# A change to a kernel

A Trainium2 kernel in raw Bass. Each change is traced through the code before it is run; then its result is given, and at the end why.

## The inputs

From the reference program:

~~~python
D_MODEL = 1024
BATCH = 1
SEQ = 256
DEPTH = 2
N_A_LAYERS = DEPTH // 2
N_B_LAYERS = DEPTH - N_A_LAYERS
CONV_WIDTH = 3
FFN_HIDDEN = -(-8 * D_MODEL // (3 * 256)) * 256
N_HEADS = 16
N_KV_GROUPS = 4
HEADS_PER_GROUP = N_HEADS // N_KV_GROUPS
HEAD_DIM = 64
L_CMP = 32
D_CMP = 16
L_SLC = 64
N_SEL = 16
WINDOW = 512
CMP_HIDDEN = 256
Q_BLOCK = 64
N_KV_SETS = 6
RMS_EPS = 1e-5
NEG_INF = -1e30
FORCE_BONUS = 1e4
DEPTH_2 = 1
ATTN_WIDTH = D_MODEL // 2
ATTN_HEAD_DIM = 64
N_ATTN_HEADS = ATTN_WIDTH // ATTN_HEAD_DIM
MLSTM_WIDTH = D_MODEL - ATTN_WIDTH
N_MLSTM_HEADS = 4
MLSTM_HEAD_DIM = MLSTM_WIDTH // N_MLSTM_HEADS
MLSTM_CHUNK = 64
CONV_WIDTH_2 = 4
DILATED_PATTERNS = ((128, 1), (512, 4), (2048, 16))
ATTN_BLOCK = 128
ATTN_SCALE = ATTN_HEAD_DIM ** -0.5
D_FF = ((8 * D_MODEL // 3 + 255) // 256) * 256
N_MOD = 6
RMS_EPS_2 = 1e-6
IN_COLS = sum(IN_SPLITS)
_drawn_inputs = setup_inputs
def setup_inputs(seed=0):
    out = dict(first_inputs(seed))
    for name, value in second_inputs(seed + 1).items():
        if name != "x":
            out[name + "_2"] = value
    return out
def setup_inputs(seed=0):
    import zlib
    import numpy as np
    out = dict(_drawn_inputs(seed))
    spreads = {}
    factors = {'kv_norm': 7.14,
     'cmp_pe_k': 8.0,
     'cmp_pe_v': 8.0,
     'b_norm': 8.0,
     'f_norm': 2.959,
     'g_mix_2': 4.337,
     'b_conv_2': 64.0,
     'b_igate_2': 200.0,
     'q_norm_g_2': 8.0,
     'k_norm_g_2': 8.0,
     'mlstm_norm_g_2': 19.65,
     'g_ffn_2': 4.078}
    for name, (base, spread) in spreads.items():
        noise = np.random.default_rng([zlib.crc32(name.encode()), seed]).standard_normal(out[name].shape)
        drawn = base * np.exp(spread * noise) if base else spread * noise
        out[name] = __import__('jax').numpy.asarray(drawn.astype(out[name].dtype))
    for name, factor in factors.items():
        out[name] = (out[name] * factor).astype(out[name].dtype)
    return out
~~~

## The kernel

This version passes the check below. Parts that the changes do not touch are left out, as marked.

~~~python
from contextlib import ExitStack
import concourse.bass as bass
from concourse import mybir
F32 = mybir.dt.float32
F32R = mybir.dt.float32r
ALU = mybir.AluOpType
ACT = mybir.ActivationFunctionType
AX_X = mybir.AxisListType.X
P = 128
T = 256
TT = T // P
D = 1024
KT = D // P
FFN = 2816
FT = FFN // P
NH, NG = 16, 4
HD = 64
NH2 = 8
NM = 4
# ... lines 20 to 30 left out
CV, BG, AO = 0, 8, 12
# ... lines 32 to 36 left out
MX = F1 + FT
MO = MX + 14
F2 = MO + 4
GTOTAL = F2 + FT
FFNS = (F0, F1, F2)
MX_COLS = (0, 2, 1, 3, 4, 6, 5, 7, 10, 8, 11, 9, 12, 13)
# ... lines 43 to 64 left out
CHUNKS, CHUNK_OF = plan_chunks()
def layer_kernel(nc, t, out, last_stage=7):
    ctx = ExitStack()
    def sb(name, shape, dt=F32, on=ctx):
        return on.enter_context(nc.sbuf_tensor(name, shape, dt))
    def sem(name):
        return ctx.enter_context(nc.semaphore(name))
    g_raw = sb("g_raw", [P, 2, KT, 512])
    g_hi = sb("g_hi", [P, 2, KT, 256], F32R)
    g_lo = sb("g_lo", [P, 2, KT, 256], F32R)
    xres = sb("xres", [P, KT, T])
    opa_hi = sb("opa_hi", [P, KT, T], F32R)
    opa_lo = sb("opa_lo", [P, KT, T], F32R)
# ... lines 78 to 87 left out
    csil = sb("csil", [P, KT])
# ... lines 89 to 92 left out
    qg_raw = sb("qg_raw", [P, KT, 48], on=over_q)
    qg_hi = sb("qg_hi", [P, KT, 48], F32R, on=over_q)
    qg_lo = sb("qg_lo", [P, KT, 48], F32R, on=over_q)
    over_q.close()
    over_q = ExitStack()
    gain_sq = sb("gain_sq", [P, KT, P], on=over_q)
# ... lines 99 to 113 stand in the diff
    lstm_mask = sb("lstm_mask", [P, 384])
    sel4 = sb("sel4", [NM, NM, P])
    small = sb("small", [P, 64])
    cfac = sb("cfac", [P, TT, NH])
    over = ExitStack()
    ada_acc = sb("ada_acc", [P, 6 * D], on=over)
    ada_raw = sb("ada_raw", [P, 2, 2, 512], on=over)
    over.close()
    over = ExitStack()
    qk_a = sb("qk_a", [P, KT, T], on=over)
    v_a = sb("v_a", [P, TT, 512], on=over)
    qk_m = sb("qk_m", [P, KT, T], on=over)
# ... lines 126 to 133 stand in the diff
    opb_lo = sb("opb_lo", [P, KT, T], F32R, on=over_b)
    d_raw = sb("d_raw", [P, 2, 2, D], on=over_b)
    d_hi = sb("d_hi", [P, 2, D], F32R, on=over_b)
    d_lo = sb("d_lo", [P, 2, D], F32R, on=over_b)
    over_b.close()
    over_b = ExitStack()
# ... lines 140 to 163 left out
    rows = sb("rows", [NM, 7, T], on=over_b)
# ... lines 165 to 169 left out
    l_sq = sb("l_sq", [P, NM, T], on=over_b)
    l_out = sb("l_out", [P, NM, T], on=over_b)
    mix = sb("mix", [P, NM, T], on=over_b)
# ... lines 173 to 178 stand in the diff
    ada_loaded = [sem("ada_loaded0"), sem("ada_loaded1")]
    w2_loaded, pad_made, kc_zeroed = sem("w2_loaded"), sem("pad_made"), sem("kc_zeroed")
    stored = sem("stored")
    consts = sem("consts")
    g_hi_made, g_lo_made = sem("g_hi_made"), sem("g_lo_made")
    d_hi_made, d_lo_made = sem("d_hi_made"), sem("d_lo_made")
    side_hi, side_lo = sem("side_hi"), sem("side_lo")
    g_done, g_evac = sem("g_done"), sem("g_evac")
    d_done, tail_done = sem("d_done"), sem("tail_done")
    opa_hi_made, opa_made = sem("opa_hi_made"), sem("opa_made")
    opb_hi_made, opb_made = sem("opb_hi_made"), sem("opb_made")
    csil_made = sem("csil_made")
    ada_added, ada_summed, mod_made = sem("ada_added"), sem("ada_summed"), sem("mod_made")
# ... lines 192 to 216 left out
    ls_done, ls_made, num_done, lsq_made = sem("ls_done"), sem("ls_made"), sem("num_done"), sem("lsq_made")
    den_done, den_sq, lss_done, lms_made = sem("den_done"), sem("den_sq"), sem("lss_done"), sem("lms_made")
# ... lines 219 to 225 stand in the diff
        return ap.rearrange("p k (two n) -> p k two n", two=2)
    def pair(bank, n=T):
# ... lines 228 to 230 left out
    def gbank(g):
        return 4 + g % 4
# ... lines 233 to 236 left out
    def par_col(name, i=0, n=1):
        return par[:, ROWS[name] + i:ROWS[name] + i + n]
    def raw_step(g):
        c = CHUNK_OF[g]
        return raw_cols(c % 2, g % 2, CHUNKS[c][0] == "pair")
    def raw_cols(slot, half, paired):
        if paired:
            return halves(g_raw[:, slot, :, :])[:, :, :, half * P:(half + 1) * P]
        return g_raw[:, slot, :, half * 256:(half + 1) * 256]
    def part_view(parts, g, paired):
        return halves(parts[:, g % 2, :, :]) if paired else parts[:, g % 2, :, :]
# ... lines 248 to 267 left out
    PT_NSA = 3 * NH // 2
    def c4(ap):
        return ap.rearrange("p (x n) -> p x n", n=16)
    A_FILL = {"n0": 0, "n1": 1, "n2": 2, "attn": 3, "n5": 4, "mix": 5, "n6": 6}
# ... lines 272 to 278 stand in the diff
            eng.wait_ge(res_added, {2: 0, 4: 4, 5: 8, 7: 12}[n] + j + 1)
    Y_BASE = {5: 0, 6: 8}
    glimit = {1: F0, 2: KV, 3: F1, 4: MX, 5: MO, 6: F2, 7: GTOTAL}[last_stage]
    climit = CHUNK_OF[glimit - 1] + 1
    def released(eng, c):
# ... lines 284 to 286 left out
        if kind == "cmp":
            eng.wait_ge(cmp_hid_done, g + 1)
        else:
            eng.wait_ge(g_hi_made, g + 2)
            eng.wait_ge(g_lo_made, g + 2)
# ... lines 292 to 295 left out
        for first, n, w in ((BG, 4, t["a_w_in"][0]), (AO, 4, t["a_w_out"][0]), (KV, 6, t["w_kv"]),
                            (QG, 4, t["b_w_qg"][0]), (WO, 4, t["b_w_o"][0]),
                            (MX, 14, t["w_in_2"][0]), (MO, 4, t["w_out_2"][0])):
# ... lines 299 to 308 left out
    def by_tile(w):
        return w.rearrange("(k p) n -> p k n", p=P)
    block = ctx.enter_context(nc.Block())
    @block.sync
    def _(sp):
# ... lines 314 to 317 left out
        def load_g(c):
# ... lines 319 to 326 left out
            wa, wb, ca, cb = weight_of(g)
# ... lines 328 to 330 left out
            if MX <= g < MO:
                for i in range(2):
                    col = 256 * MX_COLS[g - MX + i]
# ... lines 334 to 339 left out
        def load_d(f, c, slot):
            src = down_weight(f).rearrange("(c j p) n -> p c j n", j=2, p=P)
            sp.dma_start(d_raw[:, slot:slot + 1, :, :], src[:, bass.ds(c, 1), :, :]).then_inc(d_loaded[slot], 16)
        def load_ffn(f):
            c0, g0, d0, dc0 = CHUNK_OF[FFNS[f]], FFNS[f], FT * f, FT // 2 * f
            for c in range(3):
                load_g(c0 + c)
                if c == 0 and f > 0:
                    sp.wait_ge(g_done, (WO if f == 1 else MO) + 1)
                if dc0 + c >= 2:
                    sp.wait_ge(d_hi_made, 2 * (dc0 + c - 1))
                    sp.wait_ge(d_lo_made, 2 * (dc0 + c - 1))
                load_d(f, c, (dc0 + c) % 2)
            wa, wb = ffn_weights(f)
            with sp.Fori(0, 4) as i:
                for r in range(2):
                    sp.wait_ge(g_hi_made, i * 4 + (g0 + 4 + 2 * r))
                    sp.wait_ge(g_lo_made, i * 4 + (g0 + 4 + 2 * r))
                    load_pair((c0 + 3 + r) % 2, wa, wb, i * 512 + 256 * (3 + r), i * 512 + 256 * (3 + r))
                    sp.wait_ge(d_hi_made, i * 4 + (d0 + 4 + 2 * r))
                    sp.wait_ge(d_lo_made, i * 4 + (d0 + 4 + 2 * r))
                    load_d(f, i * 2 + (3 + r), (dc0 + 3 + r) % 2)
# ... lines 362 to 373 stand in the diff
            if g in FFNS:
                load_ffn(FFNS.index(g))
                c += FT // 2
            else:
# ... lines 378 to 381 left out
                if g == KV + 4:
                    sp.wait_ge(d_done, FT)
                    for w in range(2):
                        sp.dma_start(w2_k[:, :, w, :], t["cmp_w2_k"].rearrange("(a p) n -> p a n", p=P)).then_inc(w2_loaded, 16)
                    sp.dma_start(w2_v[:, :, :], t["cmp_w2_v"].rearrange("(a p) n -> p a n", p=P)).then_inc(w2_loaded, 16)
        for j in range(4):
            piece_ready(sp, last_stage, j)
            sp.dma_start(out[:, 2 * j:2 * j + 2, :], xres[:, 2 * j:2 * j + 2, :]).then_inc(stored, 16)
        sp.wait_ge(stored, 64)
    @block.gpsimd
    def _(pool):
        made = [0]
        def const(ins):
            made[0] += 1
            ins.then_inc(consts, 1)
            pool.wait_ge(consts, made[0])
        const(pool.memset(ident[:, :], 0.0))
        const(pool.affine_select(out=ident[:, :], in_=ident[:, :], compare_op=ALU.not_equal, fill=1.0,
                                 base=0, pattern=[[-1, P]], channel_multiplier=1))
# ... lines 401 to 406 left out
        def load_ada(first, last):
            for m in range(first, last):
                n, k = m // 4, m % 4 * 2
                if m >= 2:
                    pool.wait_ge(ada_added, 2 * (m - 1))
                pool.dma_start(ada_raw[:, m % 2, :, :],
                               w_ada[:, k:k + 2, n * 512:(n + 1) * 512]).then_inc(ada_loaded[m % 2], 16)
# ... lines 414 to 416 left out
        for a, lo, w in ((1, 0, 256), (0, 256, 128)):
# ... lines 418 to 423 left out
        const(pool.iota(cd, pattern=[[-P, TT], [16, 16]], base=0, channel_multiplier=-1,
                        allow_small_or_imprecise_dtypes=True))
        const(pool.tensor_scalar(cd, cd, 15.5, None, ALU.add))
        const(pool.affine_select(out=cd, in_=cd, compare_op=ALU.is_ge, fill=NEG, base=-31,
                                 pattern=[[P, TT], [-16, 16]], channel_multiplier=1))
# ... lines 429 to 432 left out
        const(pool.affine_select(out=any_vis[:, 0:1], in_=any_vis[:, 0:1], compare_op=ALU.is_ge, fill=0.0,
                                 base=-31, pattern=[[0, 1]], channel_multiplier=1))
        const(pool.memset(blk16, 1.0))
        const(pool.affine_select(out=blk16, in_=blk16, compare_op=ALU.is_ge, fill=0.0, base=0,
                                 pattern=[[-16, 8]], channel_multiplier=1))
        const(pool.affine_select(out=blk16, in_=blk16, compare_op=ALU.is_ge, fill=0.0, base=15,
                                 pattern=[[16, 8]], channel_multiplier=-1))
        const(pool.memset(lstm_mask[:, :], 0.0))
        for lo, w in ((0, 256), (256, 128)):
# ... lines 442 to 451 stand in the diff
            for h in range(NH):
                if h >= 2:
                    pool.wait_ge(shifted, h - 1)
                pool.tensor_scalar(bias_h[:, h % 2, :], dist[:, :], SLOPES[h], None, ALU.mult).then_inc(bias_made, 1)
        if last_stage >= 5:
            for k in range(KT):
# ... lines 458 to 471 stand in the diff
                                     pattern=[[1, 256]], channel_multiplier=-1))
            pool.wait_ge(comb_done, 2)
            const(pool.tensor_tensor(dil_count[:, :], dil_count[:, :], dil_mask[:, :], ALU.add))
            for a, lo, w in ((1, 0, 256), (0, 256, 128)):
                v = dil_count[:, lo:lo + w]
                const(pool.affine_select(out=v, in_=v, compare_op=ALU.is_ge, fill=0.0, base=P * a,
                                         pattern=[[-1, w]], channel_multiplier=1))
            const(pool.tensor_scalar(dil_mask[:, :], dil_count[:, :], 0.5, NEG, ALU.is_lt, ALU.mult))
            assert made[0] == c_dil
    @block.scalar
    def _(act):
        def split_g(g):
# ... lines 484 to 493 stand in the diff
            act.activation(part_view(g_hi, g, paired), raw_step(g), ACT.Copy).then_inc(g_hi_made, 1)
        def gained_hi(n, j, buf, signal, gain, first=0):
            piece_ready(act, n, j)
            for k in (2 * j, 2 * j + 1):
                act.activation(buf[:, k, :], xres[:, k, :], ACT.Identity, scale=par_col(gain, first + k)).then_inc(signal, 1)
        def squares(n, j):
            piece_ready(act, n, j)
            act.activation(ybuf[:, 2 * j:2 * j + 2, :], xres[:, 2 * j:2 * j + 2, :], ACT.Square).then_inc(sq_made, 1)
# ... lines 502 to 505 left out
        def product_and_gained(first, n, buf, signal, gain, gain_first):
            for s in range(5):
                if s < 4:
                    act.wait_ge(g_done, first + s + 1)
# ... lines 510 to 530 left out
        def ffn(f):
            g0, d0, c0, dc0 = FFNS[f], FT * f, CHUNK_OF[FFNS[f]], FT // 2 * f
            def step(i, r, tail=False, first=False, ahead=False):
                s4 = i * 4
                g = gu[:, r % 2, 0, :]
                if f < 2:
                    act.wait_ge(gu_made, s4 + (d0 + r + 1))
                    act.activation(g, g, ACT.Silu).then_inc(silu_made, 1)
                else:
                    act.wait_ge(g_done, s4 + (g0 + r + 1))
                    act.activation(g, ps[:, gbank(g0 + r), 0:T], ACT.Silu).then_inc(silu_made, 1)
                if not tail and not ahead:
                    c = c0 + (r + 2) // 2
                    act.wait_ge(g_loaded[c % 2], i * 32 + 32 * (c // 2 + 1))
                    act.wait_ge(g_done, s4 + (g0 + r + 1))
                    act.activation(part_view(g_hi, g0 + r, True), raw_cols(c % 2, r % 2, True),
                                   ACT.Copy).then_inc(g_hi_made, 1)
                act.wait_ge(hid_made, s4 + (d0 + r + 1))
                if not first or d0 + r >= 2:
                    act.wait_ge(d_done, s4 + (d0 + r - 1))
                act.activation(hid_hi[:, r % 2, :], gu[:, r % 2, 1, :], ACT.Copy).then_inc(hid_hi_made, 1)
                c = dc0 + r // 2
                free = None if first and d0 + r < 2 else s4 + (d0 + r - 1)
                split_d(r % 2, c % 2, i * 16 + 16 * (c // 2 + 1), free, r % 2)
                if tail:
                    split_g(g0 + 20 + r + 2)
# ... lines 557 to 595 stand in the diff
            act.activation(opb_hi[:, 2 * s:2 * s + 2, :], ybuf[:, 2 * s:2 * s + 2, :], ACT.Copy).then_inc(opb_hi_made, 1)
        product_and_gained(AO, 1, opa_hi, opa_hi_made, "f_norm", 0)
# ... lines 598 to 831 left out
    def _(dve):
# ... lines 833 to 837 left out
        def split_g(g):
            if g >= glimit:
                return
            paired = CHUNKS[CHUNK_OF[g]][0] == "pair"
            dve.wait_ge(g_hi_made, g + 1)
            dve.tensor_tensor(part_view(g_lo, g, paired), raw_step(g), part_view(g_hi, g, paired).bitcast(F32),
                              ALU.subtract).then_inc(g_lo_made, 1)
        def add_squares(n, pieces=(1, 2, 3)):
            for j in pieces:
                dve.wait_ge(sq_made, 4 * norm_index(n) + j + 1)
                ins = dve.tensor_tensor(ybuf[:, 0:2, :], ybuf[:, 0:2, :], ybuf[:, 2 * j:2 * j + 2, :], ALU.add)
# ... lines 849 to 852 left out
        def norm_parts(scale, fills):
            for hi, lo, hi_signal, hi0, lo_signal, gain, bias in fills:
# ... lines 855 to 859 left out
                for k in range(KT):
# ... lines 861 to 864 left out
                    if bias is None:
                        ins = dve.tensor_tensor(lo[:, k, :], ybuf[:, k, :], h, ALU.subtract)
                    else:
                        ins = dve.scalar_tensor_tensor(out=lo[:, k, :], in0=ybuf[:, k, :], scalar=mod_col(bias + k),
                                                       in1=h, op0=ALU.add, op1=ALU.subtract)
                    ins.then_inc(lo_signal, 1)
        def gained_lo(j, hi, lo, hi_signal, hi0, lo_signal, gain, first=0):
            for k in (2 * j, 2 * j + 1):
                dve.wait_ge(hi_signal, hi0 + k + 1)
                dve.scalar_tensor_tensor(out=lo[:, k, :], in0=xres[:, k, :], scalar=par_col(gain, first + k),
                                         in1=hi[:, k, :].bitcast(F32), op0=ALU.mult,
                                         op1=ALU.subtract).then_inc(lo_signal, 1)
# ... lines 877 to 881 left out
        def split_d(dslot, slot, n, j):
            dve.wait_ge(d_hi_made, n)
            dve.tensor_tensor(d_lo[:, dslot, :], d_raw[:, slot, j, :], d_hi[:, dslot, :].bitcast(F32),
                              ALU.subtract).then_inc(d_lo_made, 1)
        def ada_pair(f, i, q):
            m0 = 24 * f + q
            dve.wait_ge(ada_loaded[q % 2], i * 32 + 16 * (m0 // 2 + 1))
            acc = ada_acc[:, bass.ds(i * 512 + 3072 * f, 512)]
            for half in range(2):
                k, raw = 2 * q + half, ada_raw[:, q % 2, half, :]
                if k == 0:
                    ins = dve.tensor_scalar(acc, raw, csil[:, 0:1], None, ALU.mult)
                else:
                    dve.wait_ge(ada_added, i * 8 + 48 * f + k)
                    ins = dve.scalar_tensor_tensor(out=acc, in0=raw, scalar=csil[:, k:k + 1], in1=acc,
# ... lines 897 to 903 stand in the diff
                                     in1=par_col("g_ffn_2" if half else "g_mix_2", 0, 8),
                                     op0=ALU.add, op1=ALU.mult).then_inc(mod_made, 1)
        def ffn(f, norm, fill=None, gain=None, bias=None, follow=None):
            g0, d0, c0, dc0 = FFNS[f], FT * f, CHUNK_OF[FFNS[f]], FT // 2 * f
            def step(i, r, tail=False, ahead=False):
                s4 = i * 4
                g, u = gu[:, r % 2, 0, :], gu[:, r % 2, 1, :]
                if f < 2:
                    dve.wait_ge(g_done, s4 + (g0 + r + 1))
                    dve.tensor_tensor(gu[:, r % 2, :, :], pair(gbank(g0 + r)),
                                      rstd[:, :].unsqueeze(1).to_broadcast([P, 2, T]), ALU.mult).then_inc(gu_made, 1)
                    dve.wait_ge(gu_made, s4 + (d0 + r + 1))
                    dve.wait_ge(silu_made, s4 + (d0 + r + 1))
                    dve.tensor_tensor(u, g, u, ALU.mult).then_inc(hid_made, 1)
                else:
                    dve.wait_ge(silu_made, s4 + (d0 + r + 1))
                    dve.tensor_tensor(u, g, ps[:, gbank(g0 + r), T:2 * T], ALU.mult).then_inc(hid_made, 1)
                if not tail and not ahead:
                    c = c0 + (r + 2) // 2
                    dve.wait_ge(g_hi_made, s4 + (g0 + r + 3))
                    dve.tensor_tensor(part_view(g_lo, g0 + r, True), raw_cols(c % 2, r % 2, True),
                                      part_view(g_hi, g0 + r, True).bitcast(F32), ALU.subtract).then_inc(g_lo_made, 1)
                dve.wait_ge(hid_hi_made, s4 + (d0 + r + 1))
                dve.tensor_tensor(hid_lo[:, r % 2, :], u, hid_hi[:, r % 2, :].bitcast(F32),
                                  ALU.subtract).then_inc(hid_lo_made, 1)
                c = dc0 + r // 2
# ... lines 930 to 937 stand in the diff
                invert_rms(norm)
# ... lines 939 to 942 left out
            if f == 0:
                dve.wait_ge(csil_made, 1)
            if f == 1:
                dve.wait_ge(mod_made, 1)
# ... lines 947 to 953 stand in the diff
            for r in range(2):
                step(5, r, tail=True)
            for j in range(4):
# ... lines 957 to 966 left out
                for k in (2 * j, 2 * j + 1):
                    ins = dve.scalar_tensor_tensor(out=xres[:, k, :], in0=pair(j)[:, k % 2, :], scalar=mod_col(40 + k),
                                                   in1=xres[:, k, :], op0=ALU.mult, op1=ALU.add)
                ins.then_inc(res_added, 1)
            if follow:
                follow(3)
        def evac(ins, g):
# ... lines 974 to 987 stand in the diff
            z, u = zpad[:, i % 2, :], ybuf[:, i, :]
            evac(dve.tensor_tensor(z[:, 4:T + 4], ps[:, gbank(g), T:2 * T], gu[:, i % 2, 0, :], ALU.mult), g)
            own(dve.tensor_tensor(z[:, 4:T + 4], z[:, 4:T + 4], r_sq, ALU.mult))
            own(dve.tensor_scalar(u, z[:, 2:T + 2], par_col("a_conv", i), None, ALU.mult))
# ... lines 992 to 1010 stand in the diff
                if s < 4:
                    dve.wait_ge(g_done, first + s + 1)
                    x = xres[:, 2 * s:2 * s + 2, :]
                    evac(dve.tensor_tensor(x, pair(gbank(first + s)), x, ALU.add), first + s)
# ... lines 1015 to 1025 left out
        if last_stage >= 3:
# ... lines 1027 to 1040 left out
            for s in range(6):
# ... lines 1042 to 1066 left out
                if s == 0:
                    dve.wait_ge(kv_copied, 1)
# ... lines 1069 to 1074 stand in the diff
                evac(dve.scalar_tensor_tensor(out=q_t[:, 2 * s:2 * s + 2, :], in0=pair(gbank(g)), scalar=HD ** -0.5,
                                              in1=r_both, op0=ALU.mult, op1=ALU.mult), g)
# ... lines 1077 to 1088 left out
            dve.wait_ge(consts, c_block1)
# ... lines 1090 to 1137 left out
            for j in range(NH // 2 + 2):
# ... lines 1139 to 1143 left out
                if j >= 2:
                    dve.wait_ge(opa_hi_made, 8 * A_FILL["attn"] + j - 1)
                    dve.tensor_tensor(opa_lo[:, j - 2, :], ps[:, 7, 0:T],
                                      opa_hi[:, j - 2, :].bitcast(F32), ALU.subtract).then_inc(opa_made, 1)
# ... lines 1148 to 1150 left out
        if last_stage >= 5:
            total = gu[:, 1, :, :]
            for j in range(1, 4):
                dve.wait_ge(sq_made, 4 * 4 + j + 1)
                ins = dve.tensor_tensor(total, ybuf[:, 0:2, :] if j == 1 else total, ybuf[:, 2 * j:2 * j + 2, :], ALU.add)
                if j < 3:
                    own(ins)
                else:
                    ins.then_inc(sq_added, 1)
# ... lines 1160 to 1162 left out
            dve.scalar_tensor_tensor(out=r_next, in0=rstd[:, :], scalar=1e-6 * D, in1=ps[:, 0, T:2 * T],
                                     op0=ALU.mult, op1=ALU.add).then_inc(ms_made, 1)
# ... lines 1165 to 1171 stand in the diff
                evac(dve.tensor_copy(qk_a[:, 2 * b:2 * b + 2, :], pair(gbank(g))), g)
            def scale_residual(s):
                for k in (2 * s, 2 * s + 1):
                    ins = dve.scalar_tensor_tensor(out=xres[:, k, :], in0=xres[:, k, :],
                                                   scalar=par_col("final_norm", k), in1=rstd[:, :],
                                                   op0=ALU.mult, op1=ALU.mult)
                ins.then_inc(res_added, 1)
            def scale_heads(s):
                dve.wait_ge(qk_root, s + (3 if s < 2 else 5))
                for k in (2 * MX_COLS[s], 2 * MX_COLS[s] + 1):
                    ins = dve.scalar_tensor_tensor(out=qk_a[:, k, :], in0=qk_a[:, k, :],
                                                   scalar=q_gain if k < 4 else par_col("k_norm_g_2"),
                                                   in1=ybuf[:, k, :], op0=ALU.mult, op1=ALU.mult)
                ins.then_inc(qk_made, 1)
# ... lines 1186 to 1222 left out
            def conv(n):
                for w in (1, 2, 3):
                    for a in range(2):
# ... lines 1226 to 1230 left out
                        ins = dve.scalar_tensor_tensor(out=qk_m[:, i, :], in0=zpad[:, a, 1 + w:T + 1 + w],
                                                       scalar=par_col("w_conv_2", 8 * w + i), in1=qk_m[:, i, :],
                                                       op0=ALU.mult, op1=ALU.add)
                        if w < 3:
                            links[0] += 1
                            ins.then_inc(dve_own, 1)
                ins.then_inc(conv_made, 1)
# ... lines 1238 to 1248 left out
            own(dve.reciprocal(rstd[:, :], rstd[:, :]))
            split_g(MX + 2)
# ... lines 1251 to 1273 stand in the diff
            split_g(MX + 8)
            dve.wait_ge(a_turned, 1)
            dve.wait_ge(emt_made, 1)
            dve.tensor_copy(a_col[:, :, :], ps[:, 2, 256:264].rearrange("p (a n) -> p a n", a=TT)).then_inc(a_made, 1)
# ... lines 1278 to 1299 left out
        if last_stage >= 6:
# ... lines 1301 to 1332 left out
            for s in range(4):
                dve.wait_ge(g_done, MO + s + 1)
                for a in range(2):
                    k = 2 * s + a
                    ins = dve.scalar_tensor_tensor(out=xres[:, k, :], in0=pair(gbank(MO + s))[:, a, :],
# ... lines 1338 to 1347 left out
    def _(pe):
        def g_step(g, hi, lo, ready, tokens_out=False, waited=False, ks=range(KT), first_half=None):
            slot = g % 2
            b = gbank(g)
            if not waited and ks[0] == 0:
                pe.wait_ge(g_hi_made, g + 1)
                pe.wait_ge(g_lo_made, g + 1)
                if g >= 4:
                    g_free(g - 4)
            for k in ks:
                ready(k)
                if first_half is not None:
                    hi, lo = first_half if k < 4 else (opa_hi, opa_lo)
                for a in range(2):
                    for n, (w, x) in enumerate(((g_hi, hi), (g_hi, lo), (g_lo, hi))):
                        wt, xt = w[:, slot, k, :], x[:, k, :]
                        st = dict(start=(k == 0 and a == 0 and n == 0), stop=(k == KT - 1 and n == 2),
                                  skip_group_check=True)
                        if tokens_out:
                            mm = pe.matmul(pair(b)[:, a, :], xt[:, a * P:(a + 1) * P], wt, **st)
                        else:
                            mm = pe.matmul(pair(b)[:, a, :], wt[:, a * P:(a + 1) * P], xt, **st)
            if ks[-1] == KT - 1:
                mm.then_inc(g_done, 1)
        def g_free(g):
            for f, first in enumerate(FFNS):
                if first <= g < first + FT:
                    pe.wait_ge(hid_made, FT * f + g - first + 1)
# ... lines 1376 to 1380 left out
        def no_wait(k):
            pass
        def filled(signal, before, per=1):
            return lambda k: pe.wait_ge(signal, before + k // per + 1)
        def a_filled(fill):
            return filled(opa_made, 8 * A_FILL[fill])
        def sum_squares(n):
# ... lines 1388 to 1390 left out
                    pe.wait_ge(sq_made, 4 * norm_index(n) + 4)
                mm = pe.matmul(ps[:, 0, 0:T], ones[:, :], ybuf[:, k, :], start=(k == 0), stop=(k == (7 if n == 6 else 1)))
# ... lines 1393 to 1399 stand in the diff
        def both_squares():
            pe.wait_ge(consts, c_gain)
            for k in range(KT):
# ... lines 1403 to 1411 left out
        def ffn(f, norm, hi, lo, ready):
            g0, d0 = FFNS[f], FT * f
# ... lines 1414 to 1416 left out
            g_step(g0 + 1, hi, lo, no_wait)
# ... lines 1418 to 1431 left out
            def both(i, r, s):
                pe.wait_ge(g_hi_made, i * 4 + (g0 + r + 3))
                pe.wait_ge(g_lo_made, i * 4 + (g0 + r + 3))
# ... lines 1435 to 1438 left out
                g_step(g0 + r + 2, hi, lo, no_wait, waited=True)
# ... lines 1440 to 1443 left out
                for r in range(4):
                    both(i, r, None)
# ... lines 1446 to 1453 stand in the diff
            g_step(BG + s, opa_hi, opa_lo, no_wait)
        for s in range(4):
            g_step(AO + s, opb_hi, opb_lo, filled(opb_made, 0, 2))
        if last_stage >= 2:
            ffn(0, 1, opa_hi, opa_lo, a_filled("n1"))
        if last_stage >= 3:
            for s in range(6):
                g_step(KV + s, opa_hi, opa_lo, a_filled("n2") if s == 0 else no_wait, tokens_out=s in (3, 5))
# ... lines 1462 to 1468 left out
            def cmp_hidden(w):
                c = CHUNKS.index(("cmp", w))
                pe.wait_ge(b_cmp_made, 2 * w + 2)
                pe.wait_ge(g_loaded[c % 2], 32 * (c // 2 + 1))
# ... lines 1473 to 1558 left out
            for j in range(NH // 2 + 1):
# ... lines 1560 to 1563 left out
                if j < NH // 2:
                    turn(j)
            for s in range(4):
                g_step(WO + s, opa_hi, opa_lo, a_filled("attn") if s == 0 else no_wait)
# ... lines 1568 to 1574 stand in the diff
                for a, lo, w in ((1, 0, 256), (0, 256, 128)):
                    for i, r in ((0, 4), (1, 16)):
# ... lines 1577 to 1587 stand in the diff
                if s == 1:
# ... lines 1589 to 1594 left out
            def dil_scores(p):
# ... lines 1596 to 1601 left out
                else:
                    pe.wait_ge(shifted, NH + 2 * p)
# ... lines 1604 to 1610 left out
            def dil_turn(p):
# ... lines 1612 to 1618 left out
                for e in range(2):
                    pe.wait_ge(scaled, NH + 2 * p + e + 1)
# ... lines 1621 to 1636 left out
            def cast_args(heads):
                for m in heads:
# ... lines 1639 to 1651 stand in the diff
                    pe.wait_ge(rows_made, 1)
                    for m in range(NM):
                        mm = pe.matmul(ps[32 * m:32 * m + 32, 2, 0:T], sel4[:, m, 0:32], rows[:, 6, :], start=True, stop=True)
                    mm.then_inc(emt_cast, 1)
                    for a in range(TT):
# ... lines 1657 to 1662 stand in the diff
                    dil_turn(0)
                if s == 8:
                    pe.wait_ge(shifted, NH + 4)
# ... lines 1666 to 1738 left out
def kernel(**inputs):
# ... lines 1740 to 1743 left out
    laid = {name: np.ascontiguousarray(value) for name, value in inputs.items()}
    packed = []
    for name in ROWS:
        a = laid.pop(name)
        if name in ("q_norm_g_2", "k_norm_g_2"):
            a = np.concatenate([a, a], axis=-1)
        packed.append(feature_rows(a))
    laid["params"] = np.concatenate(packed, axis=0).T
    laid["if_bias"] = np.concatenate([laid.pop("b_igate_2"), laid.pop("b_fgate_2")], axis=0).T
    laid["x"] = laid["x"][0].T.reshape(KT, P, T).transpose(1, 0, 2)
    arrays, t = {}, {}
    for name, value in laid.items():
        a = np.ascontiguousarray(value)
        arrays["in_" + name] = a
# ... lines 1758 to 1764 left out
~~~

## The check

Each version is built for the chip and then run in the instruction-level simulator with its race detector on. The run must end, and the outputs must be finite and agree with the reference within bounds. A version can fail by a data race, a semaphore race, a deadlock, NaN or inf, wrong values, a read of memory that it has not written, or a refusal by the build. The simulator fills memory that was never written with NaN and refuses most reads of bytes that still belong to an earlier tile.

## Change 1, to the kernel above

~~~diff
--- before.py
+++ after.py
@@ -99,15 +99,18 @@
     sb("pad_q", [P, 3 * KT * 48 - KT * P], on=over_q)
     ctx.push(over_q)
     if_raw = sb("if_raw", [P, KT, 8])
-    if_hi = sb("if_hi", [P, KT, 8], F32R)
-    if_lo = sb("if_lo", [P, KT, 8], F32R)
-    if_bias = sb("if_bias", [NM, 2])
+    if_hi = sb("if_hi", [P, KT, 36], F32R)
+    if_lo = sb("if_lo", [P, KT, 36], F32R)
+    if_bias = sb("if_bias", [36, 1])
     gates = sb("gates", [P, TT, 48])
     nmax = sb("nmax", [P, 2, 8])
     zsum = sb("zsum", [P, 2, 8])
     fac = sb("fac", [P, 2, 8])
     dist = sb("dist", [P, 384])
-    cmp_bias = sb("cmp_bias", [P, TT, NH, 16])
+    over_c = ExitStack()
+    cmp_bias = sb("cmp_bias", [P, TT, NH, 16], on=over_c)
+    over_c.close()
+    comb = sb("comb", [16, 2, T])
     any_vis = sb("any_vis", [P, TT])
     dil_count = sb("dil_count", [P, 384])
     dil_mask = sb("dil_mask", [P, 384])
@@ -126,8 +129,7 @@
     v_m = sb("v_m", [P, TT, 512], on=over)
     og_s = sb("og_s", [P, NM, T], on=over)
     a_col = sb("a_col", [P, TT, NM], on=over)
-    comb = sb("comb", [16, 2, T], on=over)
-    sb("pad_a", [P, 8192 - 7168 - 8 - 512], on=over)
+    sb("pad_a", [P, 8192 - 7168 - 8], on=over)
     ctx.push(over)
     over_b = ExitStack()
     opb_hi = sb("opb_hi", [P, KT, T], F32R, on=over_b)
@@ -173,6 +175,7 @@
     over_b.close()
     sb("over_b_extent", [P, 12288])
     ps = ctx.enter_context(nc.psum_tensor("ps", [P, 8, 512], F32))
+    first_hi, first_lo = sem("first_hi"), sem("first_lo")
     x_loaded, par_loaded, side_loaded = sem("x_loaded"), sem("par_loaded"), sem("side_loaded")
     g_loaded, first_loaded = [sem("g_loaded0"), sem("g_loaded1")], sem("first_loaded")
     d_loaded = [sem("d_loaded0"), sem("d_loaded1")]
@@ -219,7 +222,7 @@
     lroot_made, lroot_cast, mix_made = sem("lroot_made"), sem("lroot_cast"), sem("mix_made")
     dve_own = sem("dve_own")
     conv_ready_made = sem("conv_ready_made")
-    c_basic, c_block1 = 6, 6 + 21
+    c_basic, c_block1 = 6, 6 + 23
     c_gain = c_block1 + 8
     c_comb, c_dil = c_gain + 3, c_gain + 3 + 6
     def halves(ap):
@@ -272,7 +275,7 @@
     B_FILL = {"b": 4, "n3": 12}
     def piece_ready(eng, n, j):
         if n == 0:
-            eng.wait_ge(x_loaded, 16)
+            eng.wait_ge(x_loaded, 16 * (j // 2 + 1))
         elif n in (1, 3, 6):
             eng.wait_ge(g_evac, evacs({1: AO, 3: WO, 6: MO}[n] + j))
         else:
@@ -362,12 +365,15 @@
         def load_side(eng):
             eng.dma_start(qg_raw[:, :, :], by_tile(t["b_w_qg"][0])[:, :, D:D + 48]).then_inc(side_loaded, 16)
             eng.dma_start(if_raw[:, :, :], by_tile(t["w_in_2"][0])[:, :, 3584:3592]).then_inc(side_loaded, 16)
-            eng.dma_start(if_bias[:, :], t["if_bias"]).then_inc(side_loaded, 16)
+            for i in range(2):
+                eng.dma_start(if_bias[32 * i:32 * i + NM, :], t["if_bias"][:, i:i + 1]).then_inc(side_loaded, 16)
         wa, wb, ca, cb = weight_of(0)
-        for half, signal in ((0, first_loaded), (1, g_loaded[0])):
+        for k in (0, 4):
             for b, (w, col) in enumerate(((wa, ca), (wb, cb))):
-                sp.dma_start(raw_cols(0, half, True)[:, :, b, :],
-                             by_tile(w)[:, :, col + half * P:col + half * P + P]).then_inc(signal, 16)
+                sp.dma_start(raw_cols(0, 0, True)[:, k:k + 4, b, :],
+                             by_tile(w)[:, k:k + 4, col:col + P]).then_inc(first_loaded, 16)
+        for b, (w, col) in enumerate(((wa, ca), (wb, cb))):
+            sp.dma_start(raw_cols(0, 1, True)[:, :, b, :], by_tile(w)[:, :, col + P:col + 2 * P]).then_inc(g_loaded[0], 16)
         c = 1
         while c < climit:
             g = CHUNKS[c][1] if CHUNKS[c][0] != "cmp" else -1
@@ -442,10 +448,13 @@
             m = lstm_mask[:, lo:lo + w]
             const(pool.affine_select(out=m, in_=m, compare_op=ALU.is_ge, fill=NEG, base=0,
                                      pattern=[[1, w]], channel_multiplier=-1))
+        const(pool.memset(if_hi[:, :, NM:32], 0.0))
+        const(pool.memset(if_lo[:, :, NM:32], 0.0))
         const(pool.memset(sel4[:, :, :], 0.0))
         const(pool.affine_select(out=sel4[:, :, :], in_=sel4[:, :, :], compare_op=ALU.not_equal, fill=1.0,
                                  base=0, pattern=[[-1, NM], [0, P]], channel_multiplier=1))
         assert made[0] == c_block1
+        pool.wait_ge(first_loaded, 64)
         load_ada(0, 26)
         if last_stage >= 3:
             pool.wait_ge(gate_done, 1)
@@ -458,14 +467,13 @@
                 g = par_col("final_norm", k)
                 const(pool.tensor_scalar(gain_sq[:, k, :], ones[:, :], g, g, ALU.mult, ALU.mult))
             assert made[0] == c_gain
-            load_ada(26, 48)
-            pool.wait_ge(ada_added, 96)
             const(pool.memset(comb[:, :, :], 0.0))
             for i, r in ((0, 4), (1, 16)):
                 v = comb[0:r, i, :].rearrange("p (m j) -> p m j", j=r)
                 const(pool.affine_select(out=v, in_=v, compare_op=ALU.not_equal, fill=1.0, base=0,
                                          pattern=[[0, T // r], [-1, r]], channel_multiplier=1))
             assert made[0] == c_comb
+            load_ada(26, 48)
             const(pool.memset(dil_mask[:, :], 1.0))
             band = dil_mask[:, 0:256]
             const(pool.affine_select(out=band, in_=band, compare_op=ALU.is_ge, fill=0.0, base=0,
@@ -484,10 +492,7 @@
             if g >= glimit:
                 return
             c = CHUNK_OF[g]
-            if g == 0:
-                act.wait_ge(first_loaded, 32)
-            else:
-                act.wait_ge(g_loaded[c % 2], 32 * (c // 2 + 1))
+            act.wait_ge(g_loaded[c % 2], 32 * (c // 2 + 1))
             if g >= 2:
                 act.wait_ge(g_done, g - 1)
             paired = CHUNKS[c][0] == "pair"
@@ -557,39 +562,47 @@
             if f < 2:
                 split_g(g0 + 2)
                 root(1 if f == 0 else 3)
+                split_g(g0 + 3)
             else:
                 root(6)
                 split_g(F2 + 1)
                 hi_of_y([(opa_hi, opa_hi_made, Y_BASE[6], 24)])
             for r in range(4):
-                step(0, r, first=True, ahead=f < 2 and r == 0)
+                step(0, r, first=True, ahead=f < 2 and r < 2)
             with act.Fori(1, 5) as i:
                 for r in range(4):
                     step(i, r)
             for r in range(2):
                 step(5, r, tail=True)
         act.dma_start(par[:, :], t["params"]).then_inc(par_loaded, 16)
-        act.dma_start(xres[:, :, :], t["x"]).then_inc(x_loaded, 16)
+        for k in (0, 4):
+            act.dma_start(xres[:, k:k + 4, :], t["x"][:, k:k + 4, :]).then_inc(x_loaded, 16)
         act.wait_ge(consts, c_basic)
         act.activation(small[:, 12:14], eps[:, 0:2], ACT.Sqrt)
         act.wait_ge(par_loaded, 16)
-        split_g(0)
-        for j in range(4):
-            gained_hi(0, j, opa_hi, opa_hi_made, "a_norm")
+        for h, made in ((0, first_hi), (1, g_hi_made)):
+            ks = slice(4 * h, 4 * h + 4)
+            act.wait_ge(first_loaded, 32 * h + 32)
+            act.activation(part_view(g_hi, 0, True)[:, ks], raw_step(0)[:, ks], ACT.Copy).then_inc(made, 1)
+            for j in (2 * h, 2 * h + 1):
+                gained_hi(0, j, opa_hi, opa_hi_made, "a_norm")
         split_g(1)
         for j in range(4):
             squares(0, j)
         root(0)
-        act.activation(csil[:, :], par_col("c_2", 0, 8), ACT.Silu).then_inc(csil_made, 1)
+        split_g(CV + 2)
         for i in range(8):
             act.wait_ge(g_done, CV + i + 1)
             if i >= 2:
                 act.wait_ge(g_evac, i - 1)
             act.activation(gu[:, i % 2, 0, :], ps[:, gbank(CV + i), 0:T], ACT.Copy).then_inc(c_copied, 1)
-            split_g(CV + i + 2)
-        act.wait_ge(side_loaded, 48)
+            if i >= 1:
+                split_g(CV + i + 2)
+        act.activation(csil[:, :], par_col("c_2", 0, 8), ACT.Silu).then_inc(csil_made, 1)
+        act.wait_ge(side_loaded, 64)
         act.activation(qg_hi[:, :, :], qg_raw[:, :, :], ACT.Copy).then_inc(side_hi, 1)
-        act.activation(if_hi[:, :, :], if_raw[:, :, :], ACT.Copy).then_inc(side_hi, 1)
+        act.activation(if_hi[:, :, 0:NM], if_raw[:, :, 0:NM], ACT.Copy)
+        act.activation(if_hi[:, :, 32:36], if_raw[:, :, NM:2 * NM], ACT.Copy).then_inc(side_hi, 1)
         for s in range(4):
             split_g(BG + s + 2)
             act.wait_ge(g_evac, BG + s + 1)
@@ -897,7 +910,7 @@
                                                    op0=ALU.mult, op1=ALU.add)
                 ins.then_inc(ada_added, 1)
         def make_mod(half):
-            n, b = 24 * half, (5, gbank(MX + 1))[half]
+            n, b = 24 * half, (5, 3)[half]
             dve.wait_ge(ada_summed, half + 1)
             own(dve.tensor_tensor(mod[:, n:n + 24], ps[:, b, n:n + 24], par_col("b_ada_2", n, 24), ALU.add))
             dve.scalar_tensor_tensor(out=gmod[:, 8 * half:8 * half + 8], in0=mod[:, n + 8:n + 16], scalar=1.0,
@@ -930,8 +943,10 @@
                 split_d(r % 2, c % 2, s4 + (d0 + r + 1), r % 2)
                 if tail and r == 0:
                     split_g(g0 + 22)
+                elif ahead and r == 0:
+                    split_g(g0 + 3)
                 if f < 2:
-                    for q in (2 * r, 2 * r + 1) if tail else (r,):
+                    for q in (r,) if not tail else (0, 1) if r == 1 else ():
                         ada_pair(f, i, q)
             if f < 2:
                 split_g(g0 + 2)
@@ -947,7 +962,7 @@
                 own(dve.tensor_tensor(gmod[:, 0:8], gmod[:, 0:8], par_col("final_norm", 0, 8), ALU.mult))
                 own(dve.tensor_scalar(q_gain, par_col("q_norm_g_2"), HD ** -0.5, None, ALU.mult))
             for r in range(4):
-                step(0, r, ahead=f < 2 and r == 0)
+                step(0, r, ahead=f < 2 and r < 2)
             with dve.Fori(1, 5) as i:
                 for r in range(4):
                     step(i, r)
@@ -974,14 +989,19 @@
             ins.then_inc(g_evac, 1)
             dve.wait_ge(g_evac, evacs(g))
         dve.wait_ge(par_loaded, 16)
-        dve.wait_ge(x_loaded, 16)
-        split_g(0)
-        for j in range(4):
-            gained_lo(j, opa_hi, opa_lo, opa_hi_made, 0, opa_made, "a_norm")
+        for h, hi, lo in ((0, first_hi, first_lo), (1, g_hi_made, g_lo_made)):
+            ks = slice(4 * h, 4 * h + 4)
+            dve.wait_ge(x_loaded, 16 * h + 16)
+            dve.wait_ge(hi, 1)
+            dve.tensor_tensor(part_view(g_lo, 0, True)[:, ks], raw_step(0)[:, ks],
+                              part_view(g_hi, 0, True)[:, ks].bitcast(F32), ALU.subtract).then_inc(lo, 1)
+            for j in (2 * h, 2 * h + 1):
+                gained_lo(j, opa_hi, opa_lo, opa_hi_made, 0, opa_made, "a_norm")
         split_g(1)
         add_squares(0)
         invert_rms(0)
         own(dve.tensor_tensor(r_sq, rstd[:, :], rstd[:, :], ALU.mult))
+        split_g(CV + 2)
         for i in range(8):
             g = CV + i
             dve.wait_ge(c_copied, i + 1)
@@ -992,19 +1012,27 @@
             for w in (1, 2):
                 own(dve.scalar_tensor_tensor(out=u, in0=z[:, 2 + w:T + 2 + w], scalar=par_col("a_conv", 8 * w + i),
                                              in1=u, op0=ALU.mult, op1=ALU.add))
-            split_g(g + 2)
-        for n, (hi, lo, raw) in enumerate(((qg_hi, qg_lo, qg_raw), (if_hi, if_lo, if_raw))):
-            dve.wait_ge(side_hi, n + 1)
-            dve.tensor_tensor(lo[:, :, :], raw[:, :, :], hi[:, :, :].bitcast(F32), ALU.subtract).then_inc(side_lo, 1)
+            if i >= 1:
+                split_g(g + 2)
+        dve.wait_ge(side_hi, 1)
+        dve.tensor_tensor(qg_lo[:, :, :], qg_raw[:, :, :], qg_hi[:, :, :].bitcast(F32), ALU.subtract).then_inc(side_lo, 1)
+        dve.wait_ge(side_hi, 2)
+        for i in range(2):
+            c = slice(32 * i, 32 * i + NM)
+            ins = dve.tensor_tensor(if_lo[:, :, c], if_raw[:, :, NM * i:NM * i + NM], if_hi[:, :, c].bitcast(F32),
+                                    ALU.subtract)
+        ins.then_inc(side_lo, 1)
         for s in range(4):
             y = ybuf[:, 2 * s:2 * s + 2, :]
             own(dve.tensor_tensor(y, y, rstd[:, :].unsqueeze(1).to_broadcast([P, 2, T]), ALU.mult))
             dve.wait_ge(g_done, BG + s + 1)
             evac(dve.tensor_tensor(y, pair(gbank(BG + s)), y, ALU.mult), BG + s)
-            split_g(BG + s + 2)
+            if s < 3:
+                split_g(BG + s + 2)
             dve.wait_ge(opb_hi_made, s + 1)
             dve.tensor_tensor(opb_lo[:, 2 * s:2 * s + 2, :], y, opb_hi[:, 2 * s:2 * s + 2, :].bitcast(F32),
                               ALU.subtract).then_inc(opb_made, 1)
+        split_g(AO + 1)
         def add_product(first, *operand):
             hi, lo, hi_signal, hi0, lo_signal, gain, gain_first = operand
             for s in range(5):
@@ -1069,6 +1097,8 @@
                     cmp_blocks(0)
                 if s < 4:
                     gained_lo(s, opb_hi, opb_lo, opb_hi_made, B_FILL["b"], opb_made, "b_norm")
+                else:
+                    ada_pair(0, 5, s - 2)
             for s in range(4):
                 g = QG + s
                 dve.wait_ge(g_done, g + 1)
@@ -1165,7 +1195,6 @@
             dve.wait_ge(rms_made, 5)
             own(dve.reciprocal(r_next, r_next))
             norm_parts(r_next, [fill_a("n5", lambda k: gmod[:, k:k + 1], 0)])
-            make_mod(1)
             def evac_heads(s):
                 g, b = MX + s, MX_COLS[s]
                 dve.wait_ge(g_done, g + 1)
@@ -1251,23 +1280,26 @@
             scale_residual(0)
             evac_heads(1)
             dve.wait_ge(if_done, 1)
-            dve.wait_ge(side_loaded, 48)
+            dve.wait_ge(side_loaded, 64)
             for i in range(2):
-                dve.tensor_scalar(rows[:, i, :], ps[0:NM, 2, i * T:(i + 1) * T], if_bias[:, i:i + 1], None,
+                dve.tensor_scalar(rows[:, i, :], ps[32 * i:32 * i + NM, 2, 0:T], if_bias[32 * i:32 * i + NM, :], None,
                                   ALU.add).then_inc(if_in, 1)
             split_g(MX + 3)
             scale_residual(1)
             evac_heads(2)
             split_g(MX + 4)
             scale_residual(2)
+            ada_pair(1, 5, 2)
             evac_heads(3)
             split_g(MX + 5)
             scale_residual(3)
+            ada_pair(1, 5, 3)
             gate_rows()
             scale_heads(0)
             scale_heads(1)
             split_g(MX + 6)
             dil_shift(0)
+            make_mod(1)
             split_g(MX + 7)
             conv(0)
             dil_normalize(0)
@@ -1393,7 +1425,7 @@
             mm.then_inc(ss_done, 1)
         def ada_sum(half):
             pe.wait_ge(ada_added, 48 * half + 48)
-            b = (5, gbank(MX + 1))[half]
+            b = (5, 3)[half]
             for c in range(24 * half, 24 * half + 24):
                 mm = pe.matmul(ps[:, b, c:c + 1], ada_acc[:, c * P:(c + 1) * P], ones[:, 0:1], start=True, stop=True)
             mm.then_inc(ada_summed, 1)
@@ -1446,8 +1478,16 @@
             d_step(5, 0, 20)
             d_step(5, 1, 21)
         pe.wait_ge(consts, c_basic)
+        def first_ready(k):
+            if k == 0:
+                pe.wait_ge(first_hi, 1)
+                pe.wait_ge(first_lo, 1)
+            if k == 4:
+                pe.wait_ge(g_hi_made, 1)
+                pe.wait_ge(g_lo_made, 1)
+            pe.wait_ge(opa_made, k + 1)
         for s in range(8):
-            g_step(CV + s, opa_hi, opa_lo, a_filled("n0") if s == 0 else no_wait)
+            g_step(CV + s, opa_hi, opa_lo, first_ready if s == 0 else no_wait, waited=s == 0)
             if s == 0:
                 sum_squares(0)
         for s in range(4):
@@ -1568,7 +1608,6 @@
         if last_stage >= 4:
             ffn(1, 3, opb_hi, opb_lo, filled(opb_made, B_FILL["n3"]))
         if last_stage >= 5:
-            ada_sum(1)
             both_squares()
             def gate_inputs():
                 pe.wait_ge(consts, c_comb)
@@ -1577,11 +1616,10 @@
                         mm = pe.matmul(ps[:, 1, lo:lo + w], comb[0:r, i, a * P:(a + 1) * P], comb[0:r, i, 0:w],
                                        start=(i == 0), stop=(i == 1))
                 mm.then_inc(comb_done, 1)
-                for i in range(2):
-                    for k in range(KT):
-                        for n, (w, x) in enumerate(((if_hi, opa_hi), (if_hi, opa_lo), (if_lo, opa_hi))):
-                            mm = pe.matmul(ps[0:NM, 2, i * T:(i + 1) * T], w[:, k, NM * i:NM * i + NM], x[:, k, :],
-                                           start=(k == 0 and n == 0), stop=(k == KT - 1 and n == 2))
+                for k in range(KT):
+                    for n, (w, x) in enumerate(((if_hi, opa_hi), (if_hi, opa_lo), (if_lo, opa_hi))):
+                        mm = pe.matmul(ps[0:36, 2, 0:T], w[:, k, :], x[:, k, :],
+                                       start=(k == 0 and n == 0), stop=(k == KT - 1 and n == 2))
                 mm.then_inc(if_done, 1)
             def head_sums(s):
                 pe.wait_ge(qk_sq, s + 1)
@@ -1639,13 +1677,13 @@
                     x = ps[:, 3, m * T:(m + 1) * T] if m < 2 else ps[:, m - 2, 0:T]
                     pe.matmul(x, sel4[:, m, :], rows[:, 5, :], start=True, stop=True).then_inc(arg_cast, 1)
             for s in range(14):
-                if s == 1:
-                    pe.wait_ge(mod_made, 2)
                 g_step(MX + s, opa_hi, opa_lo, a_filled("n5") if s == 0 else no_wait, tokens_out=s in MX_V)
                 if s == 0:
                     gate_inputs()
                 if 1 <= s < 5:
                     head_sums(s - 1)
+                if s == 4:
+                    ada_sum(1)
                 if s == 5:
                     dil_scores(0)
                 if s == 6:
@@ -1657,6 +1695,7 @@
                         mm = pe.transpose(ps[:, 2, 256 + NM * a:256 + NM * a + NM], rows[:, 3, a * P:(a + 1) * P],
                                           ident[0:NM, 0:NM])
                     mm.then_inc(a_turned, 1)
+                    pe.wait_ge(mod_made, 2)
                     cast_args((0, 1))
                 if s == 7:
                     dil_scores(1)
~~~

### Trace

1. Hunks in order.
- Allocation: `if_hi`/`if_lo` grow to 36 columns and `if_bias` becomes `[36, 1]`. `comb` moves out of `over` into the bytes of `cmp_bias`, and `pad_a` is resized.
- Semaphores: `first_hi` and `first_lo` are new, and `c_block1` becomes 6+23.
- `piece_ready(0, j)` waits `x_loaded` at 16 or 32.
- SP: `if_bias` is loaded by two DMAs. Step 0's weights are loaded by four DMAs on `first_loaded`, and step 1's by two on `g_loaded[0]`.
- Pool: two memsets are added, then a wait on `first_loaded` at 64. `comb` is built before `load_ada(26, 48)`, and `pool.wait_ge(ada_added, 96)` is dropped.
- ACT: x is loaded in two DMAs, step 0 is split in halves, splits move earlier, `csil` moves later, and `if_hi` is written in two parts.
- DVE: mirror changes, with the last ada pairs moved into the KV and MX phases. `make_mod(1)` moves later and uses bank 3.
- PE: `first_ready` is new, the gate matmul has M=36, `ada_sum(1)` runs after MX step 4, and the `mod_made` wait moves to step 6.

2. Overlay bytes. `cmp_bias` is 2·16·16·4 = 2048 bytes per partition, and `comb` is 2·256·4 = 2048, so it fits exactly. `over` sums in words to 2048+1024+2048+1024+1024+8+1016 = 8192, equal to 6144+2048 for the ada buffers. The other growth is 2·8·28·4 = 1792 bytes. The full SBUF total cannot be formed from printed lines.

3. Can pool overwrite `cmp_bias` while it is read? Before `comb`'s memset pool passes `pool.wait_ge(shifted, h - 1)` up to 14. The readers of `cmp_bias` and the place of `shifted` are left out. Nothing printed shows a violation.

4. Constant counts. Two `const(pool.memset(...))` match 21 to 23. `comb` makes 1+2 = 3 constants, which matches `c_comb = c_gain + 3`. The gate matmul follows `pe.wait_ge(consts, c_comb)`, so the zero columns 4..31 exist by then. ACT and DVE write columns 0..3 and 32..35, disjoint from the memsets.

5. Gate product. `ps[0:36, 2, 0:T]` is a single group in one bank. DVE reads partitions 32..35 with the scalar `if_bias[32:36, :]` in the same quadrant. Every one of those bytes is written: two DMAs fill 0..3 and 32..35, and `side_loaded` totals 4·16 = 64, the value of both printed waits. That wait takes the whole total, so no subset of DMAs can meet it.

6. Does the same hold for `first_loaded`? SP runs `for k in (0, 4)` and, inside, two DMAs with `.then_inc(first_loaded, 16)`. Four DMAs are issued back to back with no wait between them, for a total of 64. ACT then has `act.wait_ge(first_loaded, 32 * h + 32)`. For h=1 the value is 64, the whole total. For h=0 it is 32, half the total, meant to say that both k=0 DMAs have landed.
The Trainium skill's DMA page, on why a DMA increments by 16, says the participating engines finish independently, each posting +1 after its own data. It warns that with two DMAs in flight on one semaphore, a later DMA's early completions can fill the count for an earlier one. For instance 12+12 from the k=0 pair and 4+4 from the k=4 pair also make 32. ACT then reads `raw_step(0)[:, 0:4]` while parts of the first two DMAs are outstanding.

7. Could issue on one SP queue close this? The same page, under HWDGE ordering, says completion is not FIFO per issuing engine. So the queue does not order the pairs. No other line makes ACT wait: `consts` and `par_loaded` cover other data. Replaced code used `act.wait_ge(first_loaded, 32)` against exactly two DMAs, a complete total, with the second half of the columns on `g_loaded[0]`.

8. `x_loaded` has the same form. ACT issues `xres[:, 0:4]` and `xres[:, 4:8]`, each adding 16, adjacent on its queue. `piece_ready` waits 16 for j=0 and 1, and DVE has `dve.wait_ge(x_loaded, 16 * h + 16)`, again 16 at h=0. Sixteen can be 10 from the first plus 6 from the second. `gained_hi(0, 0, ...)` then reads `xres[:, 0, :]` possibly unlanded. Two engines depend on a wait which different increments can satisfy.

9. Step 0 handoff otherwise. `first_hi` and `g_hi_made` get one increment each, and DVE answers with `first_lo` and `g_lo_made`. PE's k=0 waits the first pair, k=4 the second, and each k waits `opa_made` at k+1, matching `gained_lo`. Step 1's `g_loaded[0]` wait of 32 equals its two DMAs.

10. Split sequence. ACT makes 2 before the loop, 3..9 at i=1..7, then 10..13. DVE makes 2, 3..9, 10..12, then `split_g(AO + 1)` = 13. In an FFN with `f < 2` both engines make g0+2 and g0+3 early and skip r=0,1. ACT's g0+3 needs `g_done` g0+2, which PE reaches from `g_step(g0 + 1, ...)`. No cycle appears.

11. Ada pairs. The tail at i=5 runs q=0,1 at r=1. For f=0, q=2,3 run at KV s=4,5. At q=2 the wait is 160+32 = 192, and even slices 0..22 give 12·16 = 192. Pool's m=25 waits for 48, which is reached at s=5. For f=1, m=47 waits 92, reached after tail q=1, so pool proceeds. The place of `ada_sum(0)` is left out.

12. Overlay lifetime with late `ada_sum(1)`. The second half of `ada_acc` is words 3072..6143, under `qk_m` and `v_m`. MX steps 0..3 evacuate columns 0,2,1,3 into `qk_a`, words 0..2047, already summed. The first `qk_m` column is step 5, whose `g_done` follows `ada_sum(1)` in PE order. PE's step 6 waits `mod_made` 2 before casting into bank 3. DVE reaches `make_mod(1)` using `dil_scores(0)` from step 5, so no deadlock shows. Bank use by `head_sums` and `dil_scores` is left out.

13. Weighing. The two partial waits on shared DMA semaphores, 32 of 64 and 16 of 32, come at the kernel's start and no line closes them. The forecast is a semaphore race, with the early read of `g_raw` or `xres` as its consequence. The remaining doubt is whether the simulator orders DMAs issued on one queue. Unseen SBUF space and PSUM banks rank below.

Verdict before the run: it fails with a semaphore race (chance of passing: 23 in 100).

### Result

The version was refused by the build.

~~~text
ValueError: Your last dimension for in_if_bias ap.ap=[[2, 4]] isn't contiguous! This results in O(n) DMAs for 1 element each. Fix or silence with `dma_start(..., allow_slow_non_contiguous=True)` or `with nc.allow_non_contiguous_dma(reason=...)`, which add [1, 1] padding
  line 1799, in kernel: with layer_kernel(nc, t, out):
  line 315, in layer_kernel: @block.sync
  line 387, in _: load_side(sp)
  line 369, in load_side: eng.dma_start(if_bias[32 * i:32 * i + NM, :], t["if_bias"][:, i:i + 1]).then_inc(side_loaded, 16)
~~~

## Trying a fix

The build stops in `load_side`. Host code lays `if_bias` out as [4, 2] by `.T`, so `t["if_bias"][:, i:i + 1]` is four elements two apart, the `[[2, 4]]` of the message. The old copy took both columns, a contiguous pair per row. Change 1 set this off by taking one column per DMA. The repair copies whole rows: both DMAs now bring the [4, 2] block, to partitions 0 and 32, and each use picks column `i`. This keeps the source form that built before. No other printed DMA of the change has that stride. Behind it stand the partial waits of steps 6 and 8: an increment of the second half is ordered after neither the wait nor the counted increments. Each half of `x` and of step 0's weights therefore gets its own semaphore, waited to its whole total.

~~~diff
--- before.py
+++ after.py
@@ -102,5 +102,5 @@
     if_hi = sb("if_hi", [P, KT, 36], F32R)
     if_lo = sb("if_lo", [P, KT, 36], F32R)
-    if_bias = sb("if_bias", [36, 1])
+    if_bias = sb("if_bias", [36, 2])
     gates = sb("gates", [P, TT, 48])
     nmax = sb("nmax", [P, 2, 8])
@@ -177,4 +177,5 @@
     ps = ctx.enter_context(nc.psum_tensor("ps", [P, 8, 512], F32))
     first_hi, first_lo = sem("first_hi"), sem("first_lo")
+    x_rest, first_rest = sem("x_rest"), sem("first_rest")
     x_loaded, par_loaded, side_loaded = sem("x_loaded"), sem("par_loaded"), sem("side_loaded")
     g_loaded, first_loaded = [sem("g_loaded0"), sem("g_loaded1")], sem("first_loaded")
@@ -276,5 +277,5 @@
     def piece_ready(eng, n, j):
         if n == 0:
-            eng.wait_ge(x_loaded, 16 * (j // 2 + 1))
+            eng.wait_ge((x_loaded, x_rest)[j // 2], 16)
         elif n in (1, 3, 6):
             eng.wait_ge(g_evac, evacs({1: AO, 3: WO, 6: MO}[n] + j))
@@ -367,10 +368,10 @@
             eng.dma_start(if_raw[:, :, :], by_tile(t["w_in_2"][0])[:, :, 3584:3592]).then_inc(side_loaded, 16)
             for i in range(2):
-                eng.dma_start(if_bias[32 * i:32 * i + NM, :], t["if_bias"][:, i:i + 1]).then_inc(side_loaded, 16)
+                eng.dma_start(if_bias[32 * i:32 * i + NM, :], t["if_bias"]).then_inc(side_loaded, 16)
         wa, wb, ca, cb = weight_of(0)
         for k in (0, 4):
             for b, (w, col) in enumerate(((wa, ca), (wb, cb))):
                 sp.dma_start(raw_cols(0, 0, True)[:, k:k + 4, b, :],
-                             by_tile(w)[:, k:k + 4, col:col + P]).then_inc(first_loaded, 16)
+                             by_tile(w)[:, k:k + 4, col:col + P]).then_inc((first_loaded, first_rest)[k // 4], 16)
         for b, (w, col) in enumerate(((wa, ca), (wb, cb))):
             sp.dma_start(raw_cols(0, 1, True)[:, :, b, :], by_tile(w)[:, :, col + P:col + 2 * P]).then_inc(g_loaded[0], 16)
@@ -455,5 +456,6 @@
                                  base=0, pattern=[[-1, NM], [0, P]], channel_multiplier=1))
         assert made[0] == c_block1
-        pool.wait_ge(first_loaded, 64)
+        pool.wait_ge(first_loaded, 32)
+        pool.wait_ge(first_rest, 32)
         load_ada(0, 26)
         if last_stage >= 3:
@@ -577,5 +579,5 @@
         act.dma_start(par[:, :], t["params"]).then_inc(par_loaded, 16)
         for k in (0, 4):
-            act.dma_start(xres[:, k:k + 4, :], t["x"][:, k:k + 4, :]).then_inc(x_loaded, 16)
+            act.dma_start(xres[:, k:k + 4, :], t["x"][:, k:k + 4, :]).then_inc((x_loaded, x_rest)[k // 4], 16)
         act.wait_ge(consts, c_basic)
         act.activation(small[:, 12:14], eps[:, 0:2], ACT.Sqrt)
@@ -583,5 +585,5 @@
         for h, made in ((0, first_hi), (1, g_hi_made)):
             ks = slice(4 * h, 4 * h + 4)
-            act.wait_ge(first_loaded, 32 * h + 32)
+            act.wait_ge((first_loaded, first_rest)[h], 32)
             act.activation(part_view(g_hi, 0, True)[:, ks], raw_step(0)[:, ks], ACT.Copy).then_inc(made, 1)
             for j in (2 * h, 2 * h + 1):
@@ -992,5 +994,5 @@
         for h, hi, lo in ((0, first_hi, first_lo), (1, g_hi_made, g_lo_made)):
             ks = slice(4 * h, 4 * h + 4)
-            dve.wait_ge(x_loaded, 16 * h + 16)
+            dve.wait_ge((x_loaded, x_rest)[h], 16)
             dve.wait_ge(hi, 1)
             dve.tensor_tensor(part_view(g_lo, 0, True)[:, ks], raw_step(0)[:, ks],
@@ -1283,5 +1285,5 @@
             dve.wait_ge(side_loaded, 64)
             for i in range(2):
-                dve.tensor_scalar(rows[:, i, :], ps[32 * i:32 * i + NM, 2, 0:T], if_bias[32 * i:32 * i + NM, :], None,
+                dve.tensor_scalar(rows[:, i, :], ps[32 * i:32 * i + NM, 2, 0:T], if_bias[32 * i:32 * i + NM, i:i + 1], None,
                                   ALU.add).then_inc(if_in, 1)
             split_g(MX + 3)
~~~

Each source row is a contiguous pair again, and `side_loaded` still totals 64. Each half now waits its whole count, 32 for weights and 16 for `xres`. New risks are small: four more bytes per partition for `if_bias` and two more semaphores. Left-out lines could still wait on the old totals, which would deadlock. The larger doubt is a fault hidden so far, in the reuse of `cmp_bias` or PSUM bank 3. Chance of passing: 64 in 100.

The patched version was refused by the build.

~~~text
AssertionError: memset: ap has dtype dt.float32r, which MEMSET cannot write (the compiler back end fails NEFF generation with NCC_IXCG864, an ISA check); memset a float32 bitcast of the access pattern instead, ap.bitcast(dt.float32), which fills it with the constant's float32 bits (a float32r matmul truncates the low 12 mantissa bits of whatever the tile holds)
  line 1801, in kernel: with layer_kernel(nc, t, out):
  line 398, in layer_kernel: @block.gpsimd
  line 452, in _: const(pool.memset(if_hi[:, :, NM:32], 0.0))
~~~

### A second try, on top of the first

The first fault is gone: the build now passes `load_side` and stops later, in the Pool block, at a fault which that one hid. The run says nothing yet about the split semaphores. The message says that `if_hi[:, :, NM:32]` has dtype float32r, which MEMSET cannot write. Change 1 widened `if_hi` and `if_lo`, both `F32R`, to 36 columns and added two memsets for the gap of 28 columns, 4 to 31. Only the first is named, because the build stopped there; the second, on `if_lo`, has the same dtype and would stop it next. The other printed memsets name no `F32R` tensor. The repair can write the same zero bytes through a float32 view. Changing the tensors' dtype instead would alter the matmul's operands, so each memset takes `.bitcast(F32)`, the form that the DVE lines use on `if_hi`.

~~~diff
--- before.py
+++ after.py
@@ -450,6 +450,6 @@
             const(pool.affine_select(out=m, in_=m, compare_op=ALU.is_ge, fill=NEG, base=0,
                                      pattern=[[1, w]], channel_multiplier=-1))
-        const(pool.memset(if_hi[:, :, NM:32], 0.0))
-        const(pool.memset(if_lo[:, :, NM:32], 0.0))
+        const(pool.memset(if_hi[:, :, NM:32].bitcast(F32), 0.0))
+        const(pool.memset(if_lo[:, :, NM:32].bitcast(F32), 0.0))
         const(pool.memset(sel4[:, :, :], 0.0))
         const(pool.affine_select(out=sel4[:, :, :], in_=sel4[:, :, :], compare_op=ALU.not_equal, fill=1.0,
~~~

The view keeps the bytes, the shape and both increments of `consts`, so 6 + 23 still holds. Zero has no low mantissa bits for a float32r matmul to cut. The patch itself brings almost no risk. What remains is what no run has reached: the rest of the build, then races over `comb` in the bytes of `cmp_bias`, over bank 3 in `ada_sum(1)`, and any left-out wait on `first_loaded` or `x_loaded`. Chance of passing: 66 in 100.

The patched version passed the check.

The run confirms that the copies of whole rows and the float32 views build, and that the patched version, not run on a chip, passes simulation. The patch cures both build faults and keeps the split loads and their early start. It gives up a little space: each copy of `if_bias` brings one column that no printed line uses. The new semaphores `x_rest` and `first_rest` were never tested alone, so no run shows the race they answer.

## Why change 1 failed

Two builder rules decide, each stated in its message. In raw Bass, as here, a DMA operand's last dimension must be contiguous unless the slow form is explicitly allowed; the Trainium skill's DMA page gives the reason, since a strided last dimension lowers to one descriptor per element. And a memset may not write through a float32r access pattern.

Before the change neither applied. The load took all of `t["if_bias"]`, and `if_hi` and `if_lo` had 8 columns, written by an ACT copy and a DVE subtraction, with no gap to fill with zeros.

On a chip. The build refuses this version, so no program exists and nothing reaches a chip.

The trace in hindsight. Step 5 went wrong. It checked destination partitions and the `side_loaded` total of 64, but never formed the source pattern of `t["if_bias"][:, i:i + 1]`, although the `.T` is printed in `kernel`. Step 4 counted the two new memsets and checked their columns, but not the dtype `F32R` in the two allocation lines.

Steps 6 to 8 named partial waits of 32 out of 64 on `first_loaded` and 16 out of 32 on `x_loaded`. The counts and the DMA page support that reading, but the build stopped first, so no run shows it. The patched version does not have those waits: each half has its own semaphore, waited at its whole total. Step 13 forecast a semaphore race as the result, and that was wrong: a build refusal precedes any simulation.

To carry over. When a change makes a DMA take a slice of a DRAM array, write out the slice's step and count from the host's packing, and check that the last dimension left after size-1 dimensions drop has step 1, or that the slow form is explicitly allowed. When it adds an instruction on an existing tensor, also check that the instruction may write that tensor's dtype.
